# A change to a kernel

A Trainium2 kernel in raw Bass. Each change is traced through the code before it is run; then its result is given, and at the end why.

## The inputs

From the reference program:

~~~python
D_MODEL = 1024
BATCH = 1
SEQ = 256
DEPTH = 1
ATTN_HEADS = 8
ATTN_KV_GROUPS = 2
HEAD_DIM = 64
IDX_HEADS = 4
IDX_DIM = 64
TOPK_MAX = 256
Q_BLOCK = 128
NUM_BUCKETS = 32
MAX_DISTANCE = 128
HGRN_HEADS = 4
HGRN_DIM = 128
HGRN_CHUNK = 64
CONV_W = 512
CONV_K = 3
D_FF = 4 * D_MODEL
ATTN_W = ATTN_HEADS * HEAD_DIM
KV_W = ATTN_KV_GROUPS * HEAD_DIM
HGRN_W = HGRN_HEADS * HGRN_DIM
N_BRANCH = 3
EPS = 1e-6
SPLITS = (ATTN_W, KV_W, KV_W,
          IDX_HEADS * IDX_DIM, IDX_DIM, IDX_HEADS,
          HGRN_W, HGRN_W, HGRN_W, HGRN_W,
          CONV_W, CONV_W, CONV_W,
          N_BRANCH * D_MODEL)
D_IN_PROJ = sum(SPLITS)
DEPTH_2 = 2
CHUNK = 64
QBLOCK = 128
H_FOX = 8
H_CHK = 8
N_LEFT_CHUNKS = 8
BAND = (N_LEFT_CHUNKS + 1) * CHUNK
REL_CLIP = 256
N_REL = CHUNK - 1 + REL_CLIP + 1
FORGET_BIAS = 3.0
H_SB = 8
H_MLA = 8
Q_LORA = 384
KV_LORA = 256
NOPE_DIM = 64
ROPE_DIM = 32
V_DIM = 64
ROPE_THETA = 10000.0
D_FF_2 = 4 * D_MODEL
N_EVEN = (DEPTH_2 + 1) // 2
def setup_inputs(seed=0):
    out = dict(first_inputs(seed))
    for name, value in second_inputs(seed + 1).items():
        if name != "x":
            out[name + "_2"] = value
    return out
def setup_inputs(seed=0):
    import zlib
    import numpy as np
    out = dict(_drawn_inputs(seed))
    spreads = {}
    factors = {'q_norm_g': 8.0,
     'k_norm_g': 8.0,
     'hgrn_norm_g': 8.0,
     'ln_mlp_g': 3.003,
     'norm_mix_2': 2.672,
     'rel_bias_2': 4.986,
     'q_norm_2': 8.0,
     'kv_norm_2': 7.033}
    for name, (base, spread) in spreads.items():
        noise = np.random.default_rng([zlib.crc32(name.encode()), seed]).standard_normal(out[name].shape)
        drawn = base * np.exp(spread * noise) if base else spread * noise
        out[name] = __import__('jax').numpy.asarray(drawn.astype(out[name].dtype))
    for name, factor in factors.items():
        out[name] = (out[name] * factor).astype(out[name].dtype)
    return out
~~~

## The kernel

This version passes the check below. Parts that the changes do not touch are left out, as marked.

~~~python
from contextlib import ExitStack
import concourse.bass as bass
import numpy as np
from concourse import mybir
F32 = mybir.dt.float32
F32R = mybir.dt.float32r
I32 = mybir.dt.int32
ALU = mybir.AluOpType
ACT = mybir.ActivationFunctionType
AX = mybir.AxisListType
P = 128
S = 256
TT = S // P
D = 1024
KT = D // P
UNIT = 1024
RAW = 4
RING = 8
LEAD = 6
# ... lines 20 to 22 left out
FF = 4096
GROUP = 512
PAIRS = (FF // GROUP - 2) // 2
NG = FF // GROUP
HB = 32
NHB = S // HB
def plan():
    jobs, u, pair = {}, 0, 0
    def add(name, kind, cols, nkt):
# ... lines 32 to 34 left out
        jobs[name] = dict(kind=kind, cols=cols, nkt=nkt, kpu=kpu, u0=u, n=n, pair=pair % 2)
        u += n
        pair += 1
    def mlp(i):
        nonlocal u, pair
        jobs[f"mlp{i}"] = dict(kind="M", u0=u, n=NG * 8, pair=pair % 2)
        u += NG * 8
        pair += NG
    for name, kind, cols in (("aq", "T", 512), ("akv", "T", 260), ("iqk", "F", 384), ("hf", "F", 512),
                             ("hq", "F", 512), ("hi", "T", 512), ("cc", "F", 512), ("ch", "F", 512),
# ... lines 45 to 53 left out
    mlp(0)
# ... lines 55 to 57 left out
    jobs["woa"] = dict(kind="O", u0=u, n=8, pair=pair % 2)
    u += 8
    pair += 2
    mlp(1)
# ... lines 62 to 65 left out
    jobs["wob"] = dict(kind="O", u0=u, n=8, pair=pair % 2)
    u += 8
    pair += 2
    mlp(2)
    return jobs, u
JOBS, UNITS = plan()
# ... lines 72 to 89 left out
def model(nc, stream, const, small, pos, relb, rb2, gfin, x_in, scratch, out):
    with ExitStack() as ctx:
# ... lines 92 to 94 left out
        def sem(name):
            if name not in sems:
                sems[name] = ctx.enter_context(nc.semaphore(name))
            return sems[name]
        raw = sb("raw", [P, RAW, UNIT])
        whi = sb("whi", [P, RING, UNIT], F32R)
        wlo = sb("wlo", [P, RING, UNIT], F32R)
        x = sb("x", [P, TT, D])
        hT = [sb("hT_hi", [P, KT, S], F32R), sb("hT_lo", [P, KT, S], F32R)]
        Y = [sb("y_hi", [P, 2, 4, S], F32R), sb("y_lo", [P, 2, 4, S], F32R)]
        Y8 = [y[:].rearrange("p a b c -> p (a b) c") for y in Y]
# ... lines 106 to 111 left out
        ps = ctx.enter_context(nc.psum_tensor("ps", [P, 8, 512], F32))
# ... lines 113 to 121 left out
        def c3(ap, **k):
            return ap.rearrange("p (a b) -> p a b", **k)
# ... lines 124 to 165 left out
        relu = c3(area(2048, 0), a=2)
        sqr = area(1024)
        gbc = arena[:, 5120:6144]
# ... lines 169 to 216 left out
        bias1 = stat[:, 255:256]
        block = ctx.enter_context(nc.Block())
        def last_unit(name):
            return JOBS[name]["u0"] + JOBS[name]["n"] - 1
        by_vector = ("fq", "fk", "bq", "bk", "sq", "sk")
        evac_v_no = {"fq": 1, "fk": 2, "bq": 3, "bk": 5, "sq": 6, "sk": 7}
        emptied = [n for n in JOBS if JOBS[n]["kind"] in "TF" and not n.startswith("wo") and n not in by_vector]
        count, evac_no = 0, {}
        for n in JOBS:
            if n in emptied:
                evac_no[n] = count
                count += 1
            elif JOBS[n]["kind"] == "M":
                evac_no[n] = count
                count += NG
        pair_of, c = {}, 0
        for n in JOBS:
            pair_of[n] = c % 2
            c += {"M": NG, "O": 2}.get(JOBS[n]["kind"], 1)
        la_at = [[(2 * pair_of["cq"] + k // 2, (k % 2) * S) for k in range(3)], [(W2, k * S) for k in range(2)]]
        latent = [[y[:, 1, 0:3, :] for y in Y], [h[:, 0:2, :] for h in hT]]
        G_LAT = (G_CQ, G_CKV)
        def mixed_at(kt):
            return (kt + 4) % KT
        steps_ab = {(13 + n // 2, n % 2): [(1, n)] for n in range(16)}
        BK_END = 24
        for (u, part), steps in {(23, 0): (0,), (23, 1): (1,), (24, 0): (2,), (25, 0): (3,), (25, 1): (4, 5),
                                 (26, 0): (6, 7), (26, 1): (8,), (27, 0): (9, 10), (27, 1): (11, 12),
                                 (28, 0): (13, 14, 15)}.items():
            steps_ab[u, part] = [(2, n) for n in steps]
        steps_cd = {(24 + k, part): [(3, 4 * k + 2 * part), (3, 4 * k + 2 * part + 1)] for k in range(4) for part in (0, 1)}
        MIX_LAST = last_unit("u01")
        NORMS = ("n_mix", "n_mlp0", "n_ab", "n_mlp1", "n_cd", "n_mlp2")
        GAIN = (G_MIX, G_MLP, G_N2, G_M2, G_N2 + 8, G_M2 + 8)
        @block.sync
        def _(sp):
            for t in range(TT):
# ... lines 254 to 275 stand in the diff
                    c = slice(half * 512, (half + 1) * 512)
                    sp.dma_start(out[t * P:(t + 1) * P, c], x[:, t, c]).then_inc(sem("stored"), 16)
            sp.wait_ge(sem("stored"), 16 * 2 * TT)
        @block.tensor
        def _(pe):
            def three(o, a, b, start, stop):
                pe.matmul(o, a[0], b[0], start=start, stop=False)
                pe.matmul(o, a[0], b[1], start=False, stop=False)
                return pe.matmul(o, a[1], b[0], start=False, stop=stop)
            def wsl(u, a, b):
                return whi[:, u % RING, a:b], wlo[:, u % RING, a:b]
            order = [n for n in JOBS]
            pairs = []
            for n in order:
                k = JOBS[n]["kind"]
                if n in by_vector:
                    pairs.append((n, ("evac_v", evac_v_no[n])))
                elif k in "TF":
                    pairs.append((n, ("evac", evac_no[n] + 1) if n in emptied else None))
                elif k == "M":
                    pairs += [((n, g), ("evac", evac_no[n] + g + 1)) for g in range(NG)]
                else:
                    pairs += [((n, 0), None), ((n, 1), None)]
            idx = {n: i for i, (n, _) in enumerate(pairs)}
            def pair_free(key):
                i = idx[key]
                if i >= 2 and pairs[i - 2][1] is not None:
                    pe.wait_ge(sem(pairs[i - 2][1][0]), pairs[i - 2][1][1])
                return 2 * (i % 2)
            def unit(name, k, X, after=None, mid=None):
                j = JOBS[name]
                u = j["u0"] + k
                if k == 0:
                    j["bank"] = pair_free(name)
                pe.wait_ge(sem("lo_done"), u + 1)
                b = j["bank"]
                if j["kind"] == "F":
                    o = ps[:, b + k // 2, (k % 2) * S:(k % 2 + 1) * S]
# ... lines 314 to 330 left out
                m.then_inc(sem("used"), 1)
# ... lines 332 to 334 left out
            def y_of(slot):
                def f(kt, t):
                    c = slice(t * P, (t + 1) * P)
                    return Y[0][:, slot, kt, c], Y[1][:, slot, kt, c]
# ... lines 339 to 358 left out
            def norm(i):
                for t in range(TT):
                    pe.wait_ge(sem("n_x"), TT * i + t + 1)
                for b in range(4):
                    for k in (2 * b, 2 * b + 1):
                        for t in range(TT):
                            m = tr(ps[:, W0 + b, (k % 2) * S + t * P:(k % 2) * S + (t + 1) * P],
                                   x_n[:, t, k * P:(k + 1) * P])
                    m.then_inc(sem("n_tr"), 1)
# ... lines 368 to 414 left out
            norm(0)
# ... lines 416 to 422 left out
            def hgrn(hd, stage):
# ... lines 424 to 434 left out
                elif stage == 1:
# ... lines 436 to 458 left out
            for name in ("aq", "akv", "iqk", "hf", "hq", "hi", "cc", "ch", "cb", "hg"):
                seq += [(name, k, h_all) for k in range(JOBS[name]["n"])]
            for b, slot in ((2, 0), (1, 1), (0, 0)):
                for nm, X in ((f"g{b}0", h_all), (f"g{b}1", h_all), (f"u{b}0", y_of(slot)), (f"u{b}1", y_of(slot))):
                    seq += [(nm, k, X) for k in range(JOBS[nm]["n"])]
            for u, (name, k, X) in enumerate(seq):
# ... lines 465 to 484 left out
                if u == 11:
                    pe.wait_ge(sem("evac"), evac_no["iqk"] + 1)
# ... lines 487 to 524 left out
            def mlp(i):
                base = JOBS[f"mlp{i}"]["u0"]
                def up(g, u, r=0):
                    if g < 2:
                        b = pair_free((f"mlp{i}", g))
                    else:
                        pe.wait_ge(sem("evac"), r * 2 + (evac_no[f"mlp{i}"] + g - 1))
                        b = 2 * ((pair_of[f"mlp{i}"] + g) % 2)
                    for k in range(4):
                        pe.wait_ge(sem("lo_done"), r * 16 + (u + k + 1))
                        o = ps[:, b + k // 2, (k % 2) * S:(k % 2 + 1) * S]
                        for kt in range(KT):
                            if g == 0 and k == 0 and kt % 2 == 0:
                                pe.wait_ge(sem("n_lo"), 4 * (2 * i + 1) + kt // 2 + 1)
                            m = three(o, wsl(u + k, kt * P, (kt + 1) * P), h_all(kt), kt == 0, kt == KT - 1)
                        m.then_inc(sem("used"), 1)
                def down(g, u, r=0):
                    pe.wait_ge(sem("m_lo"), r * 2 + (NG * i + g + 1))
                    for k in range(4):
                        pe.wait_ge(sem("lo_done"), r * 16 + (u + k + 1))
                        half = k // 2
                        for t in range(TT):
                            for q in range(2):
                                kt = 2 * (k % 2) + q
                                m = three(ps[:, W0 + TT * half + t, :], y_of(g % 2)(kt, t),
                                          wsl(u + k, q * 512, (q + 1) * 512),
                                          g == 0 and kt == 0, g == NG - 1 and kt == 3)
                            if g == NG - 1 and k % 2 and t == 0:
                                m.then_inc(sem("acc"), 1)
                        m.then_inc(sem("used"), 1)
                        if g == NG - 1 and k == 2 and i < 2:
                            turn_x(2 * i + 2, 0)
                up(0, base)
                up(1, base + 4)
                down(0, base + 8)
                with pe.Fori(0, PAIRS) as r:
                    for q in range(2):
                        up(2 + q, base + 12 + 8 * q, r)
                        down(1 + q, base + 16 + 8 * q, r)
                down(NG - 1, base + 8 * NG - 4)
                if i < 2:
                    turn_x(2 * i + 2, 1)
            def out_unit(name, k, mid=None):
                j = JOBS[name]
                u = j["u0"] + k
# ... lines 570 to 572 left out
                pe.wait_ge(sem("lo_done"), u + 1)
# ... lines 574 to 582 left out
                m.then_inc(sem("used"), 1)
# ... lines 584 to 594 left out
            mlp(0)
# ... lines 596 to 603 left out
            def steps(plan, u, part):
                for a, n in plan.get((u, part), ()):
                    if (a, n) == (1, 0):
                        pe.wait_ge(sem("bm_ok"), 2)
                        pe.wait_ge(sem("evac"), evac_no["fv"] + 1)
                        pe.wait_ge(sem("evac_v"), evac_v_no["fk"])
                    if (a, n) == (2, 0):
                        pe.wait_ge(sem("evac"), evac_no["bv"] + 1)
                        pe.wait_ge(sem("y_lo"), 8)
                    if (a, n) == (3, 0):
                        pe.wait_ge(sem("ml_T"), 4)
                        pe.wait_ge(sem("evac"), evac_no["vn"] + 1)
# ... lines 616 to 653 left out
            mlp(1)
# ... lines 655 to 700 left out
            for u, (name, k) in enumerate(seq):
# ... lines 702 to 714 left out
                if 11 <= u < 19:
                    h = u - 11
                    sb_sums(h)
                    if h == 1:
                        pe.wait_ge(sem("evac"), evac_no["sv"] + 1)
                    if h >= 1:
                        sb_values(h - 1)
                    if h < 7:
                        sb_scores(h + 1)
                if u == 19:
                    sb_values(7)
                if u in (17, 20):
                    c = 0 if u == 17 else 1
                    pe.wait_ge(sem("la_n"), c + 1)
                    if c:
                        pe.wait_ge(sem("sb_lo"), 3)
                    for kt, (b, col) in enumerate(la_at[c]):
                        for t in range(TT):
                            m = tr(ps[:, b, col + t * P:col + (t + 1) * P], (cqt, ckt)[c][:, t, kt * P:(kt + 1) * P])
                    m.then_inc(sem("la_tr"), 1)
            pe.wait_ge(sem("ro_k"), 1)
            pe.wait_ge(sem("evac"), evac_no["kn"] + 1)
            mla_turn(kfl, 2)
            for k in range(4):
                out_unit("wob", k, lambda: steps(steps_cd, len(seq) + k, 0))
                steps(steps_cd, len(seq) + k, 1)
            pe.wait_ge(sem("att_on"), 8)
            tok_to_feat(y3)
            for k in range(4, 8):
                if k < 6:
                    pe.wait_ge(sem("y_lo"), 11 + k - 4)
                out_unit("wob", k)
            mlp(2)
        @block.scalar
        def _(act):
            link_no = [0]
            def link(i):
# ... lines 752 to 763 stand in the diff
                b = 2 * pair_of[name]
                act.wait_ge(sem("used"), last_unit(name) + 1)
                for s, v in wait or ():
                    act.wait_ge(sem(s), v)
                if j["kind"] == "F":
                    n = j["cols"] // P
                    src = ps[:, b:b + 2, :].rearrange("p a (b c) -> p (a b) c", b=2)[:, 0:n, :]
                else:
                    src = ps[:, b:b + 2, 0:j["cols"]]
                if name == "kn":
                    src = src.rearrange("p t (h n) -> p t h n", h=8)
                if rows is not None:
                    act.wait_ge(sem("n_rs"), rows)
                    act.activation(dst[:, 0, :], src[:, 0, :], func, scale=rs[:, 0:1])
                    act.activation(dst[:, 1, :], src[:, 1, :], func, scale=rs[:, 1:2]).then_inc(sem("evac"), 1)
                    return
                act.activation(dst, src, func, scale=scale).then_inc(sem("evac"), 1)
            def hi_x(i, b):
                act.wait_ge(sem("n_tr"), 4 * i + b + 1)
                for k in (2 * b, 2 * b + 1):
                    m = act.activation(hT[0][:, k, :], ps[:, W0 + b, (k % 2) * S:(k % 2 + 1) * S], ACT.Copy,
                                       scale=sml[:, GAIN[i] + k:GAIN[i] + k + 1])
                m.then_inc(sem("n_hi"), 1)
            def squares(i, half):
                for t in range(TT):
                    c = TT * half + t
                    act.wait_ge(sem("x_ok"), 4 * (i - 1) + c + 1)
                    act.activation(junk, x[:, t, half * 512:(half + 1) * 512], ACT.Square,
                                   accum_out=ss[:, c:c + 1]).then_inc(sem("n_ss"), 1)
                    act.wait_ge(sem("n_ss"), TT + 4 * (i - 1) + c + 1)
            def norm(i, half, u=UNITS):
                hi_x(i, 2 * half)
                hi_x(i, 2 * half + 1)
                hi(u)
                squares(i, half)
            def rsqrt(r, v, ready, count, signal):
                act.wait_ge(sem(ready), count)
# ... lines 801 to 823 left out
            def y_hi(no, slot):
                for b in range(2):
                    act.wait_ge(sem("y_tr"), 2 * no + b + 1)
                    m = act.activation(Y[0][:, slot, 2 * b:2 * b + 2, :], ps[:, W0 + b, :], ACT.Copy)
                    m.then_inc(sem("y_hi"), 1)
            act.preload_act_table_set("natural_log_exp_and_others")
            for t in range(TT):
                act.wait_ge(sem(f"x_in{t}"), 16)
                act.activation(arena[:, 2048 + t * 1024:3072 + t * 1024], x[:, t, :], ACT.Square,
                               accum_out=ss[:, t:t + 1]).then_inc(sem("n_ss"), 1)
            rsqrt(rs, nt, "n_v", 1, "n_r")
            for u in range(2):
                hi(u)
            for b in range(4):
                hi_x(0, b)
            for u in range(2, LEAD):
                hi(u)
            L1 = {
                "aq": (qraw, ACT.Copy, 1.0, ()), "akv": (kvw, ACT.Copy, 1.0, ()), "iqk": (iqk, ACT.Copy, 1.0, ()),
                "hf": (hz, ACT.Copy, 1.0, ()), "hq": (hqf, ACT.Copy, 1.0, ()),
                "hi": (hin, ACT.Copy, 1.0, ()), "cc": (ccT, ACT.Copy, 1.0, ()), "ch": (chT, ACT.Copy, 1.0, ()),
# ... lines 845 to 857 left out
            for u in range(JOBS["wo0"]["u0"]):
                if 24 <= u < 40:
                    att_step(0, u - 24)
                hi(u + LEAD)
# ... lines 862 to 864 left out
                if u in ends:
                    evac(ends[u], *L1[ends[u]])
                    if ends[u][0] == "g":
                        g = L1[ends[u]][0]
                        act.wait_ge(sem("evac"), evac_no[ends[u]] + 1)
# ... lines 870 to 876 left out
                if u == 6:
                    act.wait_ge(sem("t5_out"), 16)
                    act.dma_start(Hank, bass.AP(scratch.tensor, 0, [[1, P], [400, 8], [1, S]])).then_inc(sem("hank"), 16)
# ... lines 880 to 886 left out
                if u == 11:
                    for t in range(TT):
                        act.wait_ge(sem("idx"), t + 1)
                        b, w = (W2, P) if t == 0 else (W0, S)
                        act.activation((ir0 if t == 0 else ir1).rearrange("p (a b) c -> p a (b c)", a=2),
                                       ps[:, b:b + 2, 0:2 * w], ACT.Relu).then_inc(sem("idx_r"), 1)
# ... lines 893 to 900 left out
                if u == 34:
                    link(act.activation(hdT, c3(hE, a=32)[:, :, HB - 1], ACT.Exp, scale=-1.0))
                    link(act.activation(hW, hW, ACT.Exp))
                if u == 35:
                    act.activation(hE, hE, ACT.Exp, scale=-1.0)
                    act.activation(hX, hX, ACT.Exp, scale=-1.0).then_inc(sem("hg_e2"), 1)
                if 40 <= u < 52:
                    hd, stage = divmod(u - 40, 3)
                    if stage == 0:
                        act.wait_ge(sem("hg_kt"), hd + 1)
                        act.activation(khT[:, :, hd * P:(hd + 1) * P],
                                       ps[:, W1, 0:S].rearrange("p (a b) -> p a b", a=TT),
                                       ACT.Copy).then_inc(sem("hg_ktc"), 1)
                    if stage == 2:
                        act.wait_ge(sem("hg_o"), hd + 1)
                        act.activation(o_all[:, :, hd * P:(hd + 1) * P],
                                       ps[:, W3, 0:S].rearrange("p (a b) -> p a b", a=TT),
                                       ACT.Copy).then_inc(sem("hg_oc"), 1)
                if u == 52:
                    link(act.activation(hE, hgt.rearrange("p a b -> p (a b)"), ACT.Exp, scale=-1.0))
                    link(act.activation(hE, hE, ACT.Ln, bias=bias1))
                    act.activation(hE, hE, ACT.Exp, scale=-1.0).then_inc(sem("hg_sg"), 1)
                    rsqrt(rs20[:, 0:8], nt20[:, 0:8], "hg_v", 1, "hg_r")
                if u == 52:
                    y_hi(0, 0)
                if u == 56:
                    y_hi(1, 1)
                if u == 42:
                    act.wait_ge(sem("cv_y"), 1)
                    act.activation(Y[0][:, 0, :, :], cv_y, ACT.Copy).then_inc(sem("cv_hi"), 1)
            for u in range(JOBS["wo0"]["u0"], JOBS["mlp0"]["u0"] - 1):
                hi(u + LEAD)
                if u == JOBS["wo0"]["u0"] + 1:
                    hi_mixed(2)
                    hi_mixed(3)
                if u == JOBS["wo1"]["u0"]:
                    norm(1, 0)
# ... lines 938 to 965 stand in the diff
                else:
                    squares(6, 0)
                    squares(6, 1)
                    rsqrt(rs, nt, "n_v", 4, "n_r")
            mlp(0)
            L2 = {"fa": fa, "fv": fv, "bv": bv}
            ends = {last_unit(n): n for n in L2}
            base = JOBS["fq"]["u0"]
            def steps(plan, u, part):
                for a, n in plan.get((u, part), ()):
                    att_step(a, n)
            for u in range(29):
                if u == 22:
                    y_hi(2, 0)
                steps(steps_ab, u, 0)
                hi(base + u + LEAD)
                steps(steps_ab, u, 1)
                if u == 17:
                    evac("bv", bv, rows=1)
                if base + u in ends and u != 16:
                    evac(ends[base + u], L2[ends[base + u]], rows=1)
                if u == 4:
                    act.wait_ge(sem("fx_e"), 1)
                    link(act.activation(nt20[:, 0:16], st20[:, 0:16], ACT.Exp))
                    act.activation(nt20[:, 0:16], nt20[:, 0:16], ACT.Ln, bias=bias1).then_inc(sem("fx_ln"), 1)
            y_hi(3, 1)
            for u in range(29, 32):
                hi(base + u + LEAD)
            norm(3, 0)
            norm(3, 1, base + 32 + LEAD)
            mlp(1)
            base = JOBS["sq"]["u0"]
            L3 = {"cq": cqt, "ckv": ckt, "sv": sv, "uq0": qtk[:, :, 0:512], "uq1": qtk[:, :, 512:768],
                  "kn": kfl.rearrange("p t (h n) -> p t h n", h=8)[:, :, :, 0:64], "vn": vnt}
            ends = {last_unit(n): n for n in L3}
            n3 = JOBS["wob"]["u0"] - base
            def sb_first(h):
# ... lines 1003 to 1009 left out
            def sb_hi(p):
                act.wait_ge(sem("sb_v"), 2 * p + 2)
                act.activation(Y[0][:, 0, p, :], ps[:, W2 + p % 2, 0:S], ACT.Copy).then_inc(sem("sb_hi"), 1)
            def la_squares(c):
                src = (cqt, ckt[:, :, 0:256])[c]
                act.wait_ge(sem("evac"), evac_no[("cq", "ckv")[c]] + 1)
                for t in range(TT):
                    n = src.shape[2]
                    at = 768 * c + t * n
                    m = act.activation(kfl.rearrange("p a b -> p (a b)")[:, at:at + n], src[:, t, :], ACT.Square,
# ... lines 1020 to 1033 left out
            for u in range(n3):
# ... lines 1035 to 1045 left out
                hi(base + u + LEAD)
# ... lines 1047 to 1049 left out
                if base + u in ends:
                    n = ends[base + u]
                    evac(n, L3[n], rows=2 if n in ("cq", "ckv", "sv") else None)
                if u == 6:
                    act.wait_ge(sem("ro_a"), 1)
                    act.activation(rot, rot, ACT.Sin).then_inc(sem("ro_s"), 1)
                    act.preload_act_table_set("natural_log_exp_and_others")
                if u in (15, 18):
                    la_squares(0 if u == 15 else 1)
            ml_copy(2)
            ml_copy(3)
            for u in range(n3, n3 + 4):
                steps(steps_cd, u, 0)
                hi(base + u + LEAD)
                steps(steps_cd, u, 1)
            y_hi(4, 1)
            for u in range(4, 7):
                hi(base + n3 + u + LEAD)
            norm(5, 0)
            norm(5, 1, base + n3 + 7 + LEAD)
            mlp(2)
        @block.gpsimd
        def _(pool):
            pool.memset(hA, 0.0)
            pool.memset(hMask, 1.0).then_inc(sem("pl_link"), 1)
            pool.wait_ge(sem("pl_link"), 1)
            pool.memset(c3(hMask, a=NHB)[:, :, 0], 0.0).then_inc(sem("pl_c"), 1)
            pool.wait_ge(sem("c_in"), 16)
            pool.wait_ge(sem("evac"), evac_no["hi"] + 1)
            for hd in range(4):
                for t in range(TT):
                    if hd >= 1:
                        pool.wait_ge(sem("hg_u"), TT * hd)
                    m = pool.tensor_tensor(i4[:, t, :].rearrange("p (a b) -> p a b", a=4),
                                           hin[:, t, hd * P:(hd + 1) * P].unsqueeze(1).to_broadcast([P, 4, P]),
                                           cst[:, C_BLK:C_BLK + 4].unsqueeze(2).to_broadcast([P, 4, P]), ALU.mult)
                m.then_inc(sem("hg_i4"), 1)
        @block.vector
        def _(dve):
            link_no = [0]
            def link(i):
# ... lines 1091 to 1100 stand in the diff
                link(dve.tensor_tensor(tmp, r, r, ALU.mult))
                link(dve.tensor_tensor(tmp, tmp, v, ALU.mult))
                link(dve.tensor_scalar(tmp, tmp, -0.5, 1.5, ALU.mult, ALU.add))
                i = dve.tensor_tensor(r, r, tmp, ALU.mult)
                if signal == "dve_link":
                    link(i)
                else:
                    i.then_inc(sem(signal), 1)
            tmp2 = stat[:, 6:8]
            x_n = arena[:, 0:2048].rearrange("p (a b) -> p a b", a=TT)
            def lo_x(i, b):
                dve.wait_ge(sem("n_hi"), 4 * i + b + 1)
                for k in (2 * b, 2 * b + 1):
                    m = dve.scalar_tensor_tensor(hT[1][:, k, :], ps[:, W0 + b, (k % 2) * S:(k % 2 + 1) * S],
                                                 sml[:, GAIN[i] + k:GAIN[i] + k + 1],
                                                 hT[0][:, k, :].bitcast(F32), ALU.mult, ALU.subtract)
                m.then_inc(sem("n_lo"), 1)
            def stats(i):
                dve.wait_ge(sem("n_ss"), TT + 4 * i)
                link(dve.tensor_tensor(nt, ss[:, 0:2], ss[:, 2:4], ALU.add))
                if i % 2:
                    link(dve.tensor_scalar(nt, nt, 1.0 / D, EPS, ALU.mult, ALU.add))
                    link(dve.reciprocal(rs, nt))
                    return
                dve.tensor_scalar(nt, nt, 1.0 / D, EPS, ALU.mult, ALU.add).then_inc(sem("n_v"), 1)
                dve.wait_ge(sem("n_r"), i // 2 + 1)
                refine(rs, nt, tmp2, "n_rs")
                dve.wait_ge(sem("n_rs"), i // 2)
            def evac_v(name, dst, scale):
                dve.wait_ge(sem("used"), last_unit(name) + 1)
                b = 2 * pair_of[name]
                dve.scalar_tensor_tensor(dst, ps[:, b:b + 2, :].rearrange("p a (b c) -> p (a b) c", b=2), scale,
                                         rsB.unsqueeze(1).to_broadcast([P, 4, S]), ALU.mult,
                                         ALU.mult).then_inc(sem("evac_v"), 1)
            def evac_bank(name, dst, i):
                dve.wait_ge(sem("used"), JOBS[name]["u0"] + 2 * i + 2)
                dve.tensor_tensor(dst[:, 2 * i:2 * i + 2, :],
                                  ps[:, 2 * pair_of[name] + i, :].rearrange("p (b c) -> p b c", b=2),
# ... lines 1139 to 1161 left out
            def y_lo(no, slot):
                for b in range(2):
                    dve.wait_ge(sem("y_hi"), 2 * no + b + 1)
                    m = dve.tensor_tensor(Y[1][:, slot, 2 * b:2 * b + 2, :], ps[:, W0 + b, :].rearrange("p (a b) -> p a b", a=2),
                                          Y[0][:, slot, 2 * b:2 * b + 2, :].bitcast(F32), ALU.subtract)
                    m.then_inc(sem("y_lo"), 1)
            dve.wait_ge(sem("n_ss"), TT)
            dve.tensor_scalar(nt, ss[:, 0:2], 1.0 / D, EPS, ALU.mult, ALU.add).then_inc(sem("n_v"), 1)
# ... lines 1170 to 1174 left out
            lo(0)
            for b in range(4):
                lo_x(0, b)
            for u in range(1, LEAD):
                lo(u)
# ... lines 1180 to 1199 left out
            def mix(no):
# ... lines 1201 to 1205 left out
                dve.wait_ge(sem("evac"), evac_no[name] + 1)
# ... lines 1207 to 1216 left out
            for u in range(JOBS["wo0"]["u0"]):
# ... lines 1218 to 1225 left out
                if not 26 <= u < 40:
                    lo(u + LEAD)
                if u == 7:
                    dve.wait_ge(sem("evac"), evac_no["akv"] + 1)
# ... lines 1230 to 1272 left out
                if 38 <= u < 42:
                    if u == 38:
                        dve.wait_ge(sem("evac"), evac_no["cb"] + 1)
                    conv_tap(u - 38)
                if u == 26:
                    dve.wait_ge(sem("evac"), evac_no["hq"] + 1)
# ... lines 1279 to 1304 left out
                if 26 <= u < 40:
                    lo(u + LEAD)
# ... lines 1307 to 1328 left out
                if u == 43:
                    dve.wait_ge(sem("cv_hi"), 1)
                    dve.tensor_tensor(Y[1][:, 0, :, :], cv_y, Y[0][:, 0, :, :].bitcast(F32),
# ... lines 1332 to 1352 left out
                if u == 54:
                    dve.tensor_tensor(hF, flat(o_all), hE, ALU.mult).then_inc(sem("hg_y"), 1)
                if u == 56:
                    y_lo(1, 1)
                if u == 60:
                    mix(2)
                if u == 62:
                    mix(3)
                if u == MIX_LAST:
                    lo_mixed(0)
                    lo_mixed(1)
                    mix(5)
            def residual(r, half, bank, last, rows=False):
                for t in range(TT):
                    if t == 0:
                        dve.wait_ge(sem("acc"), 2 * r + half + 1)
                    else:
                        dve.wait_ge(sem("used"), last + 1)
                    v = x[:, t, half * 512:(half + 1) * 512]
                    if rows:
                        m = dve.scalar_tensor_tensor(v, ps[:, bank + t, :], rs[:, t:t + 1], v, ALU.mult, ALU.add)
                    else:
                        m = dve.tensor_tensor(v, v, ps[:, bank + t, :], ALU.add)
                    m.then_inc(sem("x_ok"), 1)
            for u in range(JOBS["wo0"]["u0"], JOBS["mlp0"]["u0"] - 1):
                lo(u + LEAD)
                if u == JOBS["wo0"]["u0"] + 1:
                    lo_mixed(2)
                    lo_mixed(3)
                if u == last_unit("wo0"):
                    residual(0, 0, 2 * pair_of["wo0"], u)
                if u == JOBS["wo1"]["u0"]:
                    lo_x(1, 0)
                    lo_x(1, 1)
            residual(0, 1, 2 * pair_of["wo1"], last_unit("wo1"))
            lo_x(1, 2)
            lo_x(1, 3)
            lo(JOBS["mlp0"]["u0"] - 1 + LEAD)
# ... lines 1391 to 1420 stand in the diff
                    lo_x(2 * i + 2, 3)
                    lo(base + NG * 8 - 1 + LEAD)
                stats(2 * i + 2)
            mlp(0)
            base = JOBS["fq"]["u0"]
            causal = (cs(C_CM), cst[:, C_Z:C_Z + S])
            chunked = (cs(C_CK), cst[:, C_Z2:C_Z2 + S])
            bias_of = {1: lambda h, t: bm[:, h, 0:P] if t == 0 else bm[:, h, P:3 * P],
                       2: lambda h, t: bm2[:, h, 0:P] if t == 0 else bm2[:, h, P:3 * P],
                       3: lambda h, t: chunked[t]}
            def steps(plan, u, part):
                for a, n in plan.get((u, part), ()):
                    att_step(a, n, bias_of[a])
                    if n == 9:
                        att_close(a, 0, y3 if a == 3 else y2)
            for u in range(29):
                if u == 21:
                    att_close(1, 1, y2)
                if u == 22:
                    y_lo(2, 0)
                steps(steps_ab, u, 0)
                lo(base + u + LEAD)
                steps(steps_ab, u, 1)
                if u == 1:
                    keep_rsB(1)
                if u in (3, 8, 20):
                    evac_v(*{3: ("fq", fq, 0.125), 8: ("fk", fk, 1.0), 20: ("bq", bq, 0.125)}[u])
                if u in (22, 24):
                    evac_bank("bk", bk, (u - 22) // 2)
                if u == 4:
                    dve.wait_ge(sem("evac"), evac_no["fa"] + 1)
                    link(dve.tensor_tensor(fa, fa, sml[:, G_BF:G_BF + 8].unsqueeze(1).to_broadcast([P, TT, 8]), ALU.add))
                    f = flat(fa)
                    dve.tensor_scalar(st20[:, 0:16], f, -1.0, 30.0, ALU.mult, ALU.min).then_inc(sem("fx_e"), 1)
                    dve.wait_ge(sem("fx_ln"), 1)
                    dve.scalar_tensor_tensor(f, f, -1.0, nt20[:, 0:16], ALU.mult, ALU.max).then_inc(sem("fx_n"), 1)
                if u == 5:
                    dve.wait_ge(sem("fx_cn"), 1)
# ... lines 1459 to 1479 left out
            def close_out(name, r):
                p0, u0 = 2 * pair_of[name], JOBS[name]["u0"]
                for k in range(4, 7):
                    lo(u0 + k + LEAD)
                    if k == 5:
                        residual(r, 0, p0, u0 + 5)
                    if k == 6:
                        lo_x(r + 1, 0)
                        lo_x(r + 1, 1)
                residual(r, 1, 2 - p0, u0 + 7)
                lo_x(r + 1, 2)
                lo_x(r + 1, 3)
                lo(u0 + 7 + LEAD)
                stats(r + 1)
            close_out("woa", 2)
            mlp(1)
            base = JOBS["sq"]["u0"]
            n3 = JOBS["wob"]["u0"] - base
# ... lines 1498 to 1506 left out
            def sb_split(p):
                dve.wait_ge(sem("sb_hi"), p + 1)
                dve.tensor_tensor(Y[1][:, 0, p, :], ps[:, W2 + p % 2, 0:S], Y[0][:, 0, p, :].bitcast(F32),
# ... lines 1510 to 1512 left out
            turns = rtmp[:, 64:128]
# ... lines 1514 to 1520 left out
            for u in range(n3):
# ... lines 1522 to 1526 left out
                if u not in (16, 19):
                    lo(base + u + LEAD)
                if u in (14, 16, 18, 20):
                    sb_split((u - 14) // 2)
                if u in (16, 19):
# ... lines 1532 to 1541 left out
                    lo(base + u + LEAD)
# ... lines 1543 to 1546 left out
                if u == 5:
# ... lines 1548 to 1554 left out
                    link(dve.tensor_scalar(turns, ang, 1.0 / (2 * np.pi), None, ALU.mult))
                    cosines = turns.rearrange("p (t c n) -> p t c n", t=TT, c=2)[:, :, 1, :]
                    link(dve.tensor_scalar(cosines, cosines, 0.25, None, ALU.add))
                    link(dve.tensor_scalar(turns, turns, MAGIC, None, ALU.add))
                    link(dve.tensor_scalar(turns, turns, -MAGIC, None, ALU.add))
                    for part in TURN:
                        link(dve.scalar_tensor_tensor(ang, turns, -part, ang, ALU.mult, ALU.add))
# ... lines 1562 to 1564 left out
                if u == 21:
                    dve.wait_ge(sem("ro_s"), 1)
                    dve.wait_ge(sem("evac"), evac_no["uq1"] + 1)
# ... lines 1568 to 1591 left out
            for u in range(n3, n3 + 4):
                steps(steps_cd, u, 0)
                lo(base + u + LEAD)
# ... lines 1595 to 1598 left out
            mlp(2)
            dve.wait_ge(sem("g_in"), 16)
            for t in range(TT):
                for half in range(2):
                    c = slice(half * 512, (half + 1) * 512)
                    dve.scalar_tensor_tensor(x[:, t, c], x[:, t, c], rs[:, t:t + 1], gbc[:, c], ALU.mult,
# ... lines 1605 to 1639 left out
def layout(a):
# ... lines 1641 to 1644 left out
    mats = {
        "aq": np.ascontiguousarray(w[:, 0:512].reshape(D, 2, 4, 64).transpose(0, 2, 1, 3)).reshape(D, 512), "akv": np.concatenate([w[:, 512:768], w[:, 1088:1092]], 1),
        "iqk": np.concatenate([w[:, 768:1088], w[:, 1024:1088]], 1),
        "hq": w[:, 1092:1604], "hf": w[:, 1604:2116], "hi": w[:, 2116:2628], "hg": w[:, 2628:3140],
# ... lines 1649 to 1663 left out
    for name, j in JOBS.items():
        if j["kind"] in "TF":
            parts.append(units_of(mats[name], j["kind"], j["kpu"]))
        elif j["kind"] == "O":
# ... lines 1668 to 1671 left out
        else:
            up, down = mlps[int(name[3:])]
            ups_ = [units_of(up[:, GROUP * g:GROUP * (g + 1)], "F", KT) for g in range(NG)]
            downs = [np.concatenate([units_of(down[GROUP * g:GROUP * (g + 1), 512 * h:512 * (h + 1)], "T", 2)
                                     for h in range(2)]) for g in range(NG)]
            parts.append(ups_[0])
            for g in range(1, NG):
                parts += [ups_[g], downs[g - 1]]
            parts.append(downs[NG - 1])
    stream = np.concatenate(parts)
# ... lines 1682 to 1698 left out
    return {"stream": stream, "const": constants(), "small": s,
            "pos": np.ascontiguousarray(a["positions_2"].reshape(TT, P).transpose()),
            "relb": np.ascontiguousarray(a["rel_bias"]), "rb2": rb2, "gfin": np.ascontiguousarray(a["norm_final_2"]),
            "x_in": np.ascontiguousarray(a["x"][0])}
def kernel(**inputs):
# ... lines 1704 to 1709 left out
    args.append(nc.dram_tensor("out", (S, D), F32, kind="ExternalOutput").ap())
    model(nc, *args)
    r = run_bass_kernel_spmd(nc, [arrays], core_ids=[0])
    return r.results[0]["out"].reshape(1, S, D)
~~~

## The check

Each version is built for the chip and then run in the instruction-level simulator with its race detector on. The run must end, and the outputs must be finite and agree with the reference within bounds. A version can fail by a data race, a semaphore race, a deadlock, NaN or inf, wrong values, a read of memory that it has not written, or a refusal by the build. The simulator fills memory that was never written with NaN and refuses most reads of bytes that still belong to an earlier tile.

## Change 1, to the kernel above

~~~diff
--- before.py
+++ after.py
@@ -254,22 +254,29 @@
                 sp.dma_start(x[:, t, :], x_in[t * P:(t + 1) * P, :]).then_inc(sem(f"x_in{t}"), 16)
             sp.dma_start(cst[:, 0:P], const[:, 0:P]).then_inc(sem("id_in"), 16)
             sp.dma_start(sml[:], small).then_inc(sem("id_in"), 16)
-            def load(u):
-                if u >= RAW:
+            def load(slot, u):
+                sp.dma_start(raw[:, slot, :], stream[u, :, :]).then_inc(sem(f"ld{slot}"), 16)
+            def loads(first, last):
+                whole = (last - first) // RAW
+                with sp.Fori(0, whole) as r:
+                    for slot in range(RAW):
+                        sp.wait_ge(sem("lo_done"), r * RAW + (first + slot - RAW + 1))
+                        load(slot, r * RAW + (first + slot))
+                for u in range(first + whole * RAW, last):
                     sp.wait_ge(sem("lo_done"), u - RAW + 1)
-                sp.dma_start(raw[:, u % RAW, :], stream[u]).then_inc(sem(f"ld{u % RAW}"), 16)
+                    load(u % RAW, u)
             for u in range(RAW):
-                load(u)
+                load(u, u)
             sp.dma_start(cst[:, P:N_CONST], const[:, P:N_CONST]).then_inc(sem("c_in"), 16)
             sp.dma_start(stat[0:32, 232:240], relb).then_inc(sem("relb_in"), 16)
             sp.dma_start(posi[:], pos).then_inc(sem("p_in"), 16)
-            for u in range(RAW, JOBS["mlp0"]["u0"] + 60):
-                load(u)
+            mid_mlp0 = JOBS["mlp0"]["u0"] // RAW * RAW + 60
+            mid_mlp2 = JOBS["mlp2"]["u0"] // RAW * RAW + 32
+            loads(RAW, mid_mlp0)
             sp.dma_start(Hank2, bass.AP(rb2.tensor, 0, [[1, P], [400, 8], [1, S]])).then_inc(sem("hank"), 16)
-            for u in range(JOBS["mlp0"]["u0"] + 60, UNITS):
-                load(u)
-                if u == JOBS["mlp2"]["u0"] + 30:
-                    sp.dma_start(gbc, bass.AP(gfin.tensor, 0, [[0, P], [1, D]])).then_inc(sem("g_in"), 16)
+            loads(mid_mlp0, mid_mlp2)
+            sp.dma_start(gbc, bass.AP(gfin.tensor, 0, [[0, P], [1, D]])).then_inc(sem("g_in"), 16)
+            loads(mid_mlp2, UNITS)
             for t in range(TT):
                 for half in range(2):
                     sp.wait_ge(sem("y_out"), 2 * t + half + 1)
@@ -752,12 +759,12 @@
                 link_no[0] += 1
                 i.then_inc(sem("act_link"), 1)
                 act.wait_ge(sem("act_link"), link_no[0])
-            def hi(u):
+            def hi(u, r=0):
                 if u >= UNITS:
                     return
-                act.wait_ge(sem(f"ld{u % RAW}"), 16 * (u // RAW + 1))
+                act.wait_ge(sem(f"ld{u % RAW}"), r * (16 * 16 // RAW) + 16 * (u // RAW + 1))
                 if u >= RING:
-                    act.wait_ge(sem("used"), u - RING + 1)
+                    act.wait_ge(sem("used"), r * 16 + (u - RING + 1))
                 act.activation(whi[:, u % RING, :], raw[:, u % RAW, :], ACT.Copy).then_inc(sem("hi_done"), 1)
             def evac(name, dst, func=ACT.Copy, scale=1.0, wait=None, rows=None):
                 j = JOBS[name]
@@ -938,28 +945,36 @@
             norm(1, 1, JOBS["mlp0"]["u0"] - 1 + LEAD)
             def mlp(i):
                 base = JOBS[f"mlp{i}"]["u0"]
-                def up(g, u):
-                    r = relu[:, g % 2, :]
+                def up(g, u, r=0):
+                    v = relu[:, g % 2, :]
                     b = 2 * ((pair_of[f"mlp{i}"] + g) % 2)
-                    act.wait_ge(sem("used"), u + 4)
+                    act.wait_ge(sem("used"), r * 16 + (u + 4))
                     if g >= 2:
-                        act.wait_ge(sem("m_sq"), NG * i + g - 1)
-                    act.activation(r, ps[:, b:b + 2, :].rearrange("p a b -> p (a b)"), ACT.Relu).then_inc(sem("evac"), 1)
-                    act.wait_ge(sem("evac"), evac_no[f"mlp{i}"] + g + 1)
+                        act.wait_ge(sem("m_sq"), r * 2 + (NG * i + g - 1))
+                    act.activation(v, ps[:, b:b + 2, :].rearrange("p a b -> p (a b)"), ACT.Relu).then_inc(sem("evac"), 1)
+                    act.wait_ge(sem("evac"), r * 2 + (evac_no[f"mlp{i}"] + g + 1))
                     if g >= 2:
-                        act.wait_ge(sem("used"), base + 8 * (g - 1) + 4)
-                    act.activation(Y[0][:, g % 2, :, :], c3(r, a=4), ACT.Square).then_inc(sem("m_hi"), 1)
-                g = 0
-                for k in range(NG * 8):
-                    if k < NG * 8 - 1:
-                        hi(base + k + LEAD)
-                    if k == 3:
-                        up(0, base)
-                    elif k % 8 == 7 and k < NG * 8 - 1:
-                        g += 1
-                        up(g, base + 8 * g - 4)
-                    elif k == NG * 8 - 2 and i < 2:
-                        norm(2 * i + 2, 0)
+                        act.wait_ge(sem("used"), r * 16 + (base + 8 * (g - 1) + 4))
+                    act.activation(Y[0][:, g % 2, :, :], c3(v, a=4), ACT.Square).then_inc(sem("m_hi"), 1)
+                def group(g, r=0):
+                    for k in range(8 * g - 4, 8 * g + 4):
+                        hi(base + k + LEAD, r)
+                        if k == 8 * g - 1:
+                            up(g, base + 8 * g - 4, r)
+                for k in range(4):
+                    hi(base + k + LEAD)
+                up(0, base)
+                group(1)
+                turns = PAIRS if i < 2 else PAIRS - 1
+                with act.Fori(0, turns) as r:
+                    group(2, r)
+                    group(3, r)
+                for g in range(2 + 2 * turns, NG):
+                    group(g)
+                for k in range(NG * 8 - 4, NG * 8 - 1):
+                    hi(base + k + LEAD)
+                if i < 2:
+                    norm(2 * i + 2, 0)
                 if i < 2:
                     norm(2 * i + 2, 1, base + NG * 8 - 1 + LEAD)
                     rsqrt(rs, nt, "n_v", i + 2, "n_r")
@@ -1091,10 +1106,10 @@
                 link_no[0] += 1
                 i.then_inc(sem("dve_link"), 1)
                 dve.wait_ge(sem("dve_link"), link_no[0])
-            def lo(u):
+            def lo(u, r=0):
                 if u >= UNITS:
                     return
-                dve.wait_ge(sem("hi_done"), u + 1)
+                dve.wait_ge(sem("hi_done"), r * 16 + (u + 1))
                 dve.tensor_tensor(wlo[:, u % RING, :], raw[:, u % RAW, :], whi[:, u % RING, :].bitcast(F32),
                                   ALU.subtract).then_inc(sem("lo_done"), 1)
             def refine(r, v, tmp, signal="dve_link"):
@@ -1391,30 +1406,38 @@
             stats(1)
             def mlp(i):
                 base = JOBS[f"mlp{i}"]["u0"]
-                def up(g):
-                    r = relu[:, g % 2, :]
-                    dve.wait_ge(sem("evac"), evac_no[f"mlp{i}"] + g + 1)
+                def up(g, r=0):
+                    v = relu[:, g % 2, :]
+                    dve.wait_ge(sem("evac"), r * 2 + (evac_no[f"mlp{i}"] + g + 1))
                     if g >= 1:
-                        dve.wait_ge(sem("m_lo"), NG * i + g)
-                    dve.tensor_tensor(sqr, r, r, ALU.mult).then_inc(sem("m_sq"), 1)
-                    dve.wait_ge(sem("m_sq"), NG * i + g + 1)
-                    dve.wait_ge(sem("m_hi"), NG * i + g + 1)
+                        dve.wait_ge(sem("m_lo"), r * 2 + (NG * i + g))
+                    dve.tensor_tensor(sqr, v, v, ALU.mult).then_inc(sem("m_sq"), 1)
+                    dve.wait_ge(sem("m_sq"), r * 2 + (NG * i + g + 1))
+                    dve.wait_ge(sem("m_hi"), r * 2 + (NG * i + g + 1))
                     dve.tensor_tensor(Y[1][:, g % 2, :, :], c3(sqr, a=4), Y[0][:, g % 2, :, :].bitcast(F32),
                                       ALU.subtract).then_inc(sem("m_lo"), 1)
-                g = 0
-                for k in range(NG * 8):
-                    if k < NG * 8 - 1:
-                        lo(base + k + LEAD)
-                    if k == 3:
-                        up(0)
-                    elif k % 8 == 7 and k < NG * 8 - 1:
-                        g += 1
-                        up(g)
-                    elif k == NG * 8 - 3:
+                def group(g, r=0):
+                    for k in range(8 * g - 4, 8 * g + 4):
+                        lo(base + k + LEAD, r)
+                        if k == 8 * g - 1:
+                            up(g, r)
+                for k in range(4):
+                    lo(base + k + LEAD)
+                up(0)
+                group(1)
+                turns = PAIRS if i < 2 else PAIRS - 1
+                with dve.Fori(0, turns) as r:
+                    group(2, r)
+                    group(3, r)
+                for g in range(2 + 2 * turns, NG):
+                    group(g)
+                for k in range(NG * 8 - 4, NG * 8 - 1):
+                    lo(base + k + LEAD)
+                    if k == NG * 8 - 3:
                         residual(2 * i + 1, 0, W0, base + k, True)
-                    elif k == NG * 8 - 2 and i < 2:
-                        lo_x(2 * i + 2, 0)
-                        lo_x(2 * i + 2, 1)
+                if i < 2:
+                    lo_x(2 * i + 2, 0)
+                    lo_x(2 * i + 2, 1)
                 residual(2 * i + 1, 1, W2, base + NG * 8 - 1, True)
                 if i < 2:
                     lo_x(2 * i + 2, 2)
~~~

### Trace

1. The hunks, in order.
 - SP: `load(u)` becomes `load(slot, u)`, plus `loads(first, last)`, which holds `sp.Fori(0, whole)`. It touches `raw`, `stream`, `ld0..3` and the waits on `lo_done`. The DMAs into `Hank2` and `gbc` move to `mid_mlp0` and `mid_mlp2`.
 - ACT: `hi` gains `r`, with scales of 64 on `ld` and 16 on `used`.
 - ACT `mlp`: a Python loop over 64 units becomes prologue, `group(1)`, `act.Fori(0, turns)`, tail. It touches `relu`, Y[0], PSUM pairs, `used`, `m_sq`, `evac`, `m_hi`.
 - DVE: `lo` gains `r`, with 16 on `hi_done`.
 - DVE `mlp`: the same restructuring, touching `sqr`, Y[1], `evac`, `m_lo`, `m_sq`, `m_hi`, and the place of `residual` and `lo_x`.

2. Unit numbers. An F job of 512 columns takes 4 units, and an mlp takes `NG * 8` = 64. The body of `plan` is partly left out. The printed job names and loop bounds suggest mlp0 at about 82, mlp1 about 179, mlp2 about 275 and UNITS about 339. These serve as examples only; the alignment below does not need them.

3. SP loop, first trip. `loads(4, mid_mlp0)` with `mid_mlp0` = 80 + 60 = 140 gives whole = 34. At r = 0, slot 0 waits `lo_done` ≥ 4 + 0 - 4 + 1 = 1 and loads unit 4 into slot 0. The old line waited u - 3 = 1 and used slot 4 % 4 = 0. At r = 33, slot 3 it waits for 132 + 4 = 136 and loads unit 132 + 7 = 139. Both agree with the old formulas.

4. Does the slot equal u % 4 in every call? `first` is 4, then `u0 // RAW * RAW + 60`, then `... + 32`, all multiples of 4. The middle call, 140 to 304, has 41 whole turns. The last, 304 to 339, has 8 turns (304 to 335), and the remainder 336 to 338 goes through `load(u % RAW, u)`. No unit is missed or loaded twice, and the largest `stream` index stays below UNITS.

5. Operand of the looped DMA: `stream[u, :, :]` takes an offset from the loop value, while the `raw` slot and the semaphore are Python constants per body copy. `stream` is in DRAM, and a plain DMA issued from SP is legal. The Trainium skill does not say how a register index on DRAM is written; the printed lines give no reason for a refusal. A loop value in a wait is already in use in the PE: `pe.wait_ge(sem("lo_done"), r * 16 + (u + k + 1))`.

6. Can two loads on one `ld` semaphore overlap, so that partial increments mix? The DMA page of the Trainium skill warns that two DMAs in flight on one semaphore can fill each other's count. Load u + 4 waits for `lo_done` ≥ u + 1, and lo(u) waits `hi_done` ≥ u + 1, after hi(u) waited for load u's full count. So one DMA per slot is in flight.

7. `Hank2` earlier than before? The old place followed load 141, hence `lo_done` ≥ 138; the new one follows load 139, hence ≥ 136. On DVE, lo(135) is k = 47 of mlp0 and lo(137) is k = 49. The difference in what precedes is `up(6)`, at the end of k = 47. If `Hank2` shared bytes with `relu` or `sqr`, the old place would already collide with `up(7)` at k = 55. Bytes freed before mlp0 are free at both places. The allocation line of `Hank2` is left out.

8. `gbc`, arena 5120:6144: old bound `lo_done` ≥ 275 + 27 = 302, new bound 304 - 4 = 300. lo(299) is k = 18 of mlp2 and lo(301) is k = 20. Between them DVE runs only `lo`, since `up(2)` is at k = 15 and `up(3)` at k = 23. The reader still waits `dve.wait_ge(sem("g_in"), 16)`.

9. ACT loop coverage. The old loop did up(0) after k = 3, then g = 1..7 at k = 7, 15, ..., 55. The new prologue covers k = 0..3, and group(g) covers 8g - 4 to 8g + 3 with `up` at 8g - 1. Groups 1..7 cover 4..59, and the tail 60..62. For i < 2, turns = 3 gives groups 2..7, and `range(8, 8)` is empty. For i = 2, turns = 2 gives 2..5, then 6 and 7 unrolled.

10. Does `if u >= UNITS: return`, decided at trace time, go wrong in a loop? For mlp2 the looped units reach at most base + 43 + 6 = base + 49, below base + 64. Group 7 unrolled has k = 58 and 59 giving base + 64 and 65, which return as before. Looping the third turn would have issued those two; `turns = PAIRS if i < 2 else PAIRS - 1` avoids it. For mlp0 and mlp1 the overshoot lands in the next job, as before.

11. Scales in `hi`. One turn is 16 units, 4 per raw slot, so `ld` rises 4 * 16 = 64 = 16 * 16 // RAW. Example with base 82, group 2, k = 12: u = 100, slot 0, wait 16 * 26 = 416. At r = 2 u is 132, and 16 * 34 = 544 = 416 + 128. `used` gives 93 + 32 = 125 = 132 - 8 + 1. Slots u % 8 and u % 4 survive a step of 16.

12. Scales in ACT `up`. For g = 2, r = 1 (real g = 4): `used` u + 4 + 16 is right; `m_sq` NG*i + 1 + 2 equals NG*i + 4 - 1; `evac` +2 matches one evacuation per group; and `base + 8 + 4 + 16` equals base + 8*3 + 4. Parities g % 2 and the PSUM pair repeat every two groups. The condition `g >= 2` is true for both bodies. The register `r` no longer collides, as the relu view is now `v`.

13. DVE: `m_lo`, `m_sq`, `m_hi` and `evac` each advance once per group, hence `r * 2`. `hi_done` and `lo_done` advance 16 per turn. At r = 2, g = 3 (real 7) `m_lo` asks NG*i + 7, as the old code did. `residual` still follows lo at k = 61, and `lo_x` follows lo at k = 62. The local `turns` inside `mlp` does not touch the later outer `turns = rtmp[:, 64:128]`.

14. Counters and tables. No `link` call, whose count is a Python counter, stands inside a loop body. `hi_done` and `evac` are incremented by executed instructions, so later constants such as `evac_no` still hold. The looped ACT functions are Copy, Relu and Square. The ScalarE page says that cheap functions fill every set and that a compiler pass puts a load before activations needing one.

15. Deadlock: per engine, the expanded sequence of `hi`/`up`, `lo`/`up` and loads is the old one, with only two unblocking DMAs moved earlier by two units. Nothing SP newly waits on precedes them.

16. Weighing. No fault emerged. The riskiest new access is the loop-indexed `stream[u, :, :]` read into a reused raw slot, closed by `sp.wait_ge(sem("lo_done"), r * RAW + (first + slot - RAW + 1))`. What remains is whether the builder accepts that index, and the unprinted `Hank2` region. The forecast is a pass.

Verdict before the run: it passes the check (chance of passing: 87 in 100).

### Result

The version passed the check.

## Why change 1 passed

A near version deadlocked:

~~~text
DeadlockException: Deadlock detected!
simulate(): machine quiescent with 6 timeline(s) still parked — deadlock:
  The program has branches, so an instruction said to be still to come may never run.
  Core 0: ACT is stuck at I-7625 (RegisterAlu, just before kernel.py:768): ld3 (Sem106) is 1344 and must be >= 1360. Everything found on this core that adds to it has run; SP I-203 (DMACopy, kernel.py:258) is the last in program order.
  Core 0: DVE is stuck at I-9468 (TensorTensor, kernel.py:1110): hi_done (Sem179) is 339 and must be >= 340. ACT I-7529 (Activation, kernel.py:768) adds 1 on each pass of its loop, and ACT is stuck in that loop at I-7625; 15 more instructions would add to it.
[cut]
~~~

From that version to this one:

~~~diff
--- before.py
+++ after.py
@@ -966,7 +966,10 @@
                 up(0, base)
                 group(1)
-                with act.Fori(0, PAIRS) as r:
+                turns = PAIRS if i < 2 else PAIRS - 1
+                with act.Fori(0, turns) as r:
                     group(2, r)
                     group(3, r)
+                for g in range(2 + 2 * turns, NG):
+                    group(g)
                 for k in range(NG * 8 - 4, NG * 8 - 1):
                     hi(base + k + LEAD)
@@ -1423,7 +1426,10 @@
                 up(0)
                 group(1)
-                with dve.Fori(0, PAIRS) as r:
+                turns = PAIRS if i < 2 else PAIRS - 1
+                with dve.Fori(0, turns) as r:
                     group(2, r)
                     group(3, r)
+                for g in range(2 + 2 * turns, NG):
+                    group(g)
                 for k in range(NG * 8 - 4, NG * 8 - 1):
                     lo(base + k + LEAD)
~~~

The riskiest place is the guard `if u >= UNITS: return` in `hi` and `lo`. It tests only the Python `u` when the loop body is built. The loop value enters later, in waits such as `r * (16 * 16 // RAW) + 16 * (u // RAW + 1)`.

With `PAIRS` turns the last turn of mlp2 stands for groups 6 and 7. Group 7 reaches k = 58, whose unit is base + 58 + 6 = base + 64, equal to `UNITS`. The body was built for base + 32, so the guard does not drop it.

The near version's message shows this. ACT wants `ld3` at 1360 = 16 * 85, so u // 4 = 84 in slot 3, which is unit 339. The count stops at 1344 = 16 * 84, whose last load is unit 335. `hi_done` is 339, so units 0 to 338 are done, `UNITS` is 339 and mlp2 starts at 275. DVE waits for `hi_done` ≥ 340 for the same missing unit.

In the passing version `turns = PAIRS if i < 2 else PAIRS - 1` ends the mlp2 loop at group 5, whose largest unit is base + 49. Groups 6 and 7 are unrolled, so the guard sees their true units. In mlp0 and mlp1 the overshoot is a real later unit, so `PAIRS` turns are safe. The deciding rule comes from the code; the message confirms the count.

The trace in hindsight. The forecast was right. Step 10 decided it: it named the build-time guard, the two units base + 64 and base + 65 that a third looped turn would issue, and the `turns` line that avoids them. The near version's message confirms `UNITS` = 339 and so mlp2 at 275, which step 2 gave as examples. The start of mlp0 at 82 remains a guess from left-out lines of `plan`, and steps 3, 4, 7 and 11 use it as an example. The pass settles, for builder and simulator, the loop-indexed `stream[u, :, :]` of step 5 and the earlier `Hank2` DMA of step 7, whose allocation is not printed.

To carry over. When an unrolled software pipeline with lookahead is rolled into a hardware loop, check every Python bound test in the body against the unit of the last turn, because it is decided once from the first turn's index.
